# A change to a kernel

A Trainium2 kernel in raw Bass for eight cores. Each change is traced through the code before it is run; then its result is given, and at the end why.

## The inputs

From the reference program:

~~~python
D_MODEL = 2048
BATCH = 4
SEQ = 2048
DEPTH = 1
D_MIX = D_MODEL
HEAD_DIM = 64
D_ATTN = D_MIX // 2
N_Q_HEADS = D_ATTN // HEAD_DIM
N_KV_HEADS = 2
Q_PER_KV = N_Q_HEADS // N_KV_HEADS
D_KV = N_KV_HEADS * HEAD_DIM
WINDOW = 128
BLOCK = WINDOW
D_SGU = D_MIX - D_ATTN
SGU_GROUPS = 8
SGU_GROUP_DIM = D_SGU // SGU_GROUPS
CHUNK = 128
D_IN = D_ATTN + 2 * D_KV + D_ATTN + 3 * D_SGU
EPS = 1e-6
def setup_inputs(seed: int = 0) -> dict:
    key = jax.random.key(seed)
    ks = jax.random.split(key, 14)
    f32 = jnp.float32
    x = jax.random.normal(ks[0], (BATCH, SEQ, D_MODEL), f32)
    c = jax.random.normal(ks[1], (BATCH, D_MODEL), f32)
    norm_g = 1.0 + 0.05 * jax.random.normal(ks[2], (DEPTH, D_MODEL), f32)
    w_ada = 0.5 * D_MODEL ** -0.5 * jax.random.normal(ks[3], (DEPTH, D_MODEL, 3 * D_MODEL), f32)
    b_ada = 0.02 * jax.random.normal(ks[4], (DEPTH, 3 * D_MODEL), f32)
    w_in = D_MODEL ** -0.5 * jax.random.normal(ks[5], (DEPTH, D_MODEL, D_IN), f32)
    attn_sinks = 0.5 * jax.random.normal(ks[6], (DEPTH, N_Q_HEADS), f32)
    sgu_ln_g = 1.0 + 0.05 * jax.random.normal(ks[7], (DEPTH, D_SGU), f32)
    sgu_ln_b = 0.02 * jax.random.normal(ks[8], (DEPTH, D_SGU), f32)
    sgu_w = CHUNK ** -0.5 * jax.random.normal(ks[9], (DEPTH, SGU_GROUPS, CHUNK, CHUNK), f32)
    sgu_b = 1.0 + 0.1 * jax.random.normal(ks[10], (DEPTH, SGU_GROUPS, CHUNK), f32)
    w_out = D_MIX ** -0.5 * jax.random.normal(ks[11], (DEPTH, D_MIX, D_MODEL), f32)
    final_g = 1.0 + 0.05 * jax.random.normal(ks[12], (D_MODEL,), f32)
    return {"x": x, "c": c, "norm_g": norm_g, "w_ada": w_ada, "b_ada": b_ada,
            "w_in": w_in, "attn_sinks": attn_sinks, "sgu_ln_g": sgu_ln_g,
            "sgu_ln_b": sgu_ln_b, "sgu_w": sgu_w, "sgu_b": sgu_b, "w_out": w_out,
            "final_g": final_g}
~~~

## The kernel

This version passes the check below. Parts that the changes do not touch are left out, as marked.

~~~python
import numpy as np
import concourse.bass as bass
import concourse.mybir as mybir
from concourse.bass_utils import run_bass_kernel_spmd
F32 = mybir.dt.float32
BF16 = mybir.dt.bfloat16
U32 = mybir.dt.uint32
ALU = mybir.AluOpType
AF = mybir.ActivationFunctionType
AX = mybir.AxisListType
D = 2048
T = 1024
TH = T + 128
NB = 8
D_IN = 5376
EPS = 1e-6
NCORES = 8
NEG = -1e30
Q0, U0, K0, V0, V1, GA0, VS0, GS0, OUT0 = 0, 8, 16, 17, 18, 19, 27, 35, 43
NU = 32
SC0, SH0, CO0, GT0 = 0, 4, 8, 13
SHM, COM, GTM = 4, 5, 6
SHIFT_AT = {11: 4, 13: 5, 16: 6}
GATE_AT = {23: 0, 28: 1, 30: 2, 33: 3}
OUTS = [(b, h) for h in range(2) for b in range(3)] + [(b, h) for b in range(3, 8) for h in range(2)]
FIN = [max(j for j, o in enumerate(OUTS) if o[0] == b) for b in range(8)]
MIX_AT = {42: 0, 43: 1, 44: 2, 47: 3, 49: 4, 51: 5, 53: 6, 55: 7}
PARTS = [(j, g) for j in range(3) for g in (0, 2, 1, 3, 4, 5, 6, 7)] + [(3, g) for g in (2, 3, 0, 4, 5, 1, 6, 7)]
SUMS = [(j, g) for j, g in PARTS if g >= 2]
def sum_bank(s):
    return (4, 5, 7)[s % 3]
def alike(i):
    return sum((SUMS[k][0] == 0) == (SUMS[i][0] == 0) for k in range(i))
def unit(i):
    half, r = i // 16, i % 16
    return r // 4, 4 * half + r % 4
STEP_POS = [(int(20.5 + 0.7 * k), int((20.5 + 0.7 * k) % 1 * 16)) for k in range(10)]
# ... lines 38 to 40 left out
def steps(g, ends):
    return [k for k, (sg, kc) in enumerate(STEP_POS) if sg == g and (kc == 15) == ends]
def pr(g):
    return g % 2
def done(g):
    return g + 1 if g < 2 else g - 5
def build_nc():
    nc = bass.Bass("TRN2", target_bir_lowering=False)
    def din(name, shape):
        return nc.dram_tensor(name, list(shape), F32, kind="ExternalInput").ap()
    x_d = din("x", [TH, D])
    c_d = din("c", [D])
    ng_d = din("norm_g", [D])
    wada_d = din("w_ada", [D, 3 * D])
    bada_d = din("b_ada", [3 * D])
    win_d = din("w_in", [D, D_IN])
    sink_d = din("sinks", [16])
    lng_d = din("ln_g", [1024])
    lnb_d = din("ln_b", [1024])
    sw_d = din("sgu_w", [8, 128, 128])
    sb_d = din("sgu_b", [1024])
    wout_d = din("w_out", [D, D])
    fg_d = din("final_g", [D])
    mask_d = din("masks", [128, 3 * 128])
    y_d = nc.dram_tensor("y", [T, D], F32, kind="ExternalOutput").ap()
    def shaped(ap, dims):
        if len(dims) == 1:
            return ap
        names = "abcd"[:len(dims)]
        sizes = dict(zip(names, dims))
        return ap.rearrange("p (%s) -> p %s" % (" ".join(names), " ".join(names)), **sizes)
    def own(name, dims, dtype, parts=128):
        n = int(np.prod(dims))
        return shaped(nc.alloc_sbuf_tensor("sb_" + name, [parts, n], dtype)[:, :], dims)
    def arena(name, nbytes):
        return nc.alloc_sbuf_tensor(name, [128, nbytes // 4], F32)
    def part(ar, off, dims, dtype):
        n = int(np.prod(dims)) * (2 if dtype == BF16 else 4)
        base = ar[:, off // 4:(off + n) // 4]
        if dtype == BF16:
            base = base.bitcast(BF16)
        return shaped(base, dims)
# ... lines 83 to 103 left out
    gate_bc = part(gate_a, 0, [D], F32)
# ... lines 105 to 107 left out
    V = own("V", [9, 128], BF16)
    R = own("R", [8, 128], F32)
    WT = own("WT", [8, 128], BF16)
    P = own("P", [3, 4, 132], BF16)
# ... lines 112 to 114 left out
    modrow = part(mrow_a, 0, [2, 512], F32)
# ... lines 116 to 120 left out
    selmat = own("selmat", [128], F32)
# ... lines 122 to 158 left out
    pp = [nc.alloc_psum_tensor("pp%d" % i, [128, 1024], F32) for i in range(4)]
    def pair(i):
        return pp[i][:, :]
    def pair_bf(i):
        return pp[i][:, :].bitcast(BF16).rearrange("p (c t) -> p c t", t=128)
    def bank(i, a=0, b=512, p=(0, 128)):
        return pp[i // 2][p[0]:p[1], (i % 2) * 512 + a:(i % 2) * 512 + b]
    SC = pp[2][:, :].rearrange("p (h k) -> p h k", h=4)
    PT = bank(6).bitcast(BF16)[:, 0:512].rearrange("p (h q) -> p h q", h=4)
    PV = bank(7, 0, 256)
    def sl(i, n=128):
        return slice(i * n, i * n + n)
    def sem(name):
        return nc.alloc_semaphore(name)
    d_c, d_cst, d_w, d_hp, d_gb, d_fg = sem("d_c"), sem("d_cst"), sem("d_w"), sem("d_hp"), sem("d_gb"), sem("d_fg")
    d_x = [sem("d_x%d" % i) for i in range(3)]
    d_ring = [sem("d_ring%d" % i) for i in range(7)]
    d_xd = [sem("d_xd%d" % i) for i in range(3)]
    d_od = [sem("d_od%d" % i) for i in range(3)]
    pe_su, pe_xt, pe_ada, pe_mt, pe_g = sem("pe_setup"), sem("pe_xt"), sem("pe_ada"), sem("pe_modt"), sem("pe_group")
    pe_S, pe_T, pe_PV, pe_mix, pe_sel, pe_o = sem("pe_scores"), sem("pe_ptrans"), sem("pe_pv"), sem("pe_mix"), sem("pe_gatesel"), sem("pe_out")
    act_gr, act_h, dve_ng = sem("act_gaterow"), sem("act_h"), sem("dve_halomask")
    act_su, act_sq, act_ev, act_mr, act_t = sem("act_setup"), sem("act_sq"), sem("act_hT"), sem("act_modrow"), sem("act_tanh")
    act_q, act_u, act_hs, act_k, act_e, act_fs = sem("act_q"), sem("act_u"), sem("act_shift"), sem("act_k"), sem("act_exp"), sem("act_fsq")
    dve_su, dve_xn, dve_ev, dve_mod, dve_h = sem("dve_setup"), sem("dve_xn"), sem("dve_hT"), sem("dve_mod"), sem("dve_h")
    dve_q, dve_k, dve_v, dve_ga, dve_gs, dve_u = sem("dve_q"), sem("dve_k"), sem("dve_v"), sem("dve_ga"), sem("dve_gs"), sem("dve_u")
    dve_hs, dve_cb, dve_us = sem("dve_shift"), sem("dve_corr"), sem("dve_ugate")
    pe_sp, act_sp, dve_sp = sem("pe_part"), sem("act_part"), sem("dve_part")
    dve_bs, dve_ag, dve_ln, pool_gt, dve_mx = sem("dve_bnstats"), sem("dve_bnaggr"), sem("dve_ln"), sem("pool_gate"), sem("dve_mixadd")
    dve_cp, dve_max, dve_rd, act_n, dve_pt, dve_at = sem("dve_sel"), sem("dve_max"), sem("dve_rden"), sem("act_norm"), sem("dve_pt"), sem("dve_attn")
    dve_m, dve_a, dve_fr, dve_o = sem("dve_outmul"), sem("dve_resid"), sem("dve_fsum"), sem("dve_y")
    pool_su, pool_rt, pool_rs, pool_e, pool_ln = sem("pool_setup"), sem("pool_rtmp"), sem("pool_rstd"), sem("pool_eps"), sem("pool_lnrstd")
    pool_mix, pool_ml, pool_a, pool_ft, pool_fr = sem("pool_mix"), sem("pool_mixlast"), sem("pool_resid"), sem("pool_ftmp"), sem("pool_frstd")
    def wcol(dram, c0, n=512):
        return dram[:, c0:c0 + n].rearrange("(k p) n -> p k n", p=128)
    XD = ((act_sq, 9), (dve_xn, 9))
    tiles = [("sc0", 1, ()), ("q0", 0, ()), ("sc1", 3, ()), ("q1", 2, ()),
             ("sc2", 1, ((pe_ada, 1),)), ("sc3", 5, ((act_sq, 9), (pe_su, 4))), ("u0", 4, XD),
             ("u1", 3, ((pe_ada, 2),)), ("sh0", 1, ((pe_ada, 3),)), ("sh1", 5, ((pe_ada, 4),)),
             ("kv", 6, ((dve_sp, 36),)), ("sh2", 1, ((pe_ada, 5),)), ("sh3", 5, ((pe_ada, 6),)),
             ("ga0", 1, ((pe_ada, 7),)), ("ga1", 5, ((pe_ada, 8),)), ("g0", 0, ((pe_ada, 9),)),
# ... lines 200 to 203 left out
    QUARTERED = ("q0", "q1", "u0", "ga0")
# ... lines 205 to 224 left out
    def emptied(e, g):
        if g < U0:
            e.wait_ge(act_q if g == 0 else dve_q, 1)
        elif g < K0:
            e.wait_ge(*((act_u, (g - U0) // 2 + 1) if g % 2 == 0 else (dve_u, (g - U0) // 2 + 1)))
        elif g == K0:
            e.wait_ge(act_k, 2)
            e.wait_ge(dve_k, 2)
        elif g == V0:
            e.wait_ge(act_k, 4)
            e.wait_ge(dve_v, 2)
        elif g == V1:
            e.wait_ge(dve_v, 3)
        elif g < VS0:
            e.wait_ge(dve_ga, g - GA0 + 1)
        elif g < GS0:
            e.wait_ge(dve_ln, g - VS0 + 1)
        elif g < OUT0:
            e.wait_ge(dve_gs, g - GS0 + 1)
        else:
            e.wait_ge(dve_m, 2 * (g - OUT0) + 2)
    def shifted(e, c):
        if c % 3 == 2:
            e.wait_ge(act_hs, c // 3 + 1)
        else:
            e.wait_ge(dve_hs, c + 1 - (c + 1) // 3)
    with nc.Block() as block:
        @block.sync
        def _(e):
            for b in range(9):
                if b >= 3:
                    e.wait_ge(act_sq, b - 2)
                    e.wait_ge(dve_xn, b - 2)
                e.dma_start(out=xs[b % 3], in_=x_d[sl(b), :]).then_inc(d_x[b % 3], 16)
                if b == 2:
                    e.dma_start(out=br[1:2, :], in_=sb_d.unsqueeze(0)).then_inc(d_cst, 16)
                    e.wait_ge(dve_su, 1)
                    e.dma_start(out=bl[0:1, :], in_=lnb_d.unsqueeze(0)).then_inc(d_cst, 16)
                    e.dma_start(out=hp, in_=mask_d[127:128, 0:1].partition_broadcast(128)).then_inc(d_hp, 16)
                    e.dma_start(out=sinkb, in_=sink_d.partition_broadcast(128)).then_inc(d_hp, 16)
            e.wait_ge(pe_ada, CO0 + 5)
            e.dma_start(out=gate_bc, in_=bada_d[2 * D:3 * D].partition_broadcast(128)).then_inc(d_gb, 16)
            e.wait_ge(pe_g, done(OUT0 - 1))
            for b in range(NB):
                if b >= 3:
                    e.wait_ge(d_od[b % 3], 16 * (b // 3))
                if b == 2:
                    e.wait_ge(d_ring[0], tile_at["w3"][1])
                e.dma_start(out=xd[b % 3], in_=x_d[sl(b + 1), :]).then_inc(d_xd[b % 3], 16)
                if b == 2:
                    e.dma_start(out=fg_bc, in_=fg_d.partition_broadcast(128)).then_inc(d_fg, 16)
                if b >= 2:
                    e.wait_ge(dve_o, b - 1)
                    e.dma_start(out=y_d[sl(b - 2), :], in_=xd[(b - 2) % 3]).then_inc(d_od[(b - 2) % 3], 16)
# ... lines 279 to 287 left out
        def _(e):
            def load(name):
                slot, _, free = tile_at[name]
                for s, v in free:
                    e.wait_ge(s, v)
                e.dma_start(out=ring[slot], in_=src_of[name]).then_inc(d_ring[slot], 16)
            def load_quarter(name, j):
                slot, _, free = tile_at[name]
                for s, v in free:
                    e.wait_ge(s, v)
                e.dma_start(out=ring[slot][:, 4 * j:4 * j + 4],
                            in_=src_of[name][:, 4 * j:4 * j + 4]).then_inc(d_quarter[name][j], 16)
# ... lines 300 to 311 left out
            e.memset(ssq, 0.0).then_inc(pool_su, 1)
            e.memset(selmat, 0.0).then_inc(pool_su, 1)
            e.wait_ge(pool_su, 5)
            for i in range(4):
                e.memset(selmat[32 * i:32 * i + 1, :], 1.0).then_inc(pool_su, 1)
            e.wait_ge(pool_su, 9)
            e.memset(mcur, 1.0).then_inc(pool_su, 1)
# ... lines 319 to 325 left out
            e.affine_select(out=mjp, in_=mjp, pattern=[[-1, 128]], compare_op=ALU.is_gt, fill=0.0,
                            base=0, channel_multiplier=1).then_inc(pool_su, 1)
            for b in range(9):
                e.wait_ge(act_sq, b + 1)
                e.tensor_scalar(out=rtmp[:, b:b + 1], in0=ssq[:, b:b + 1], scalar1=1.0 / D, scalar2=EPS,
                                op0=ALU.mult, op1=ALU.add).then_inc(pool_rt, 1)
                e.wait_ge(pool_rt, b + 1)
                e.tensor_tensor(out=rstd[:, b:b + 1], in0=rtmp[:, b:b + 1], in1=mhalf, op=ALU.pow).then_inc(pool_rs, 1)
                if b == 4:
                    e.wait_ge(dve_su, 6)
                    e.affine_select(out=Wtmp, in_=Wtmp, pattern=[[0, 8], [1, 128]], compare_op=ALU.is_ge, fill=0.0,
                                    base=0, channel_multiplier=-1).then_inc(pool_su, 1)
            def gate(t):
                e.wait_ge(act_gr, t + 1)
                e.wait_ge(d_gb, 16)
                o = gate_bc[:, sl(t, 512)]
                e.tensor_tensor(out=o, in0=o, in1=modrow[:, t % 2], op=ALU.add).then_inc(pool_gt, 1)
            for j in range(2, 4):
                load("sc%d" % j)
                load_quarter("q0", j)
                load_quarter("q1", j)
            for j in range(4):
                load_quarter("u0", j)
            for name in ("u1", "sh0", "sh1", "kv", "sh2", "sh3"):
                load(name)
            for j in range(4):
                load_quarter("ga0", j)
            for name in ("ga1", "g0", "vs0", "vs1", "g1"):
                load(name)
            gate(0)
            load("g2")
            for b in range(NB):
                e.wait_ge(dve_ag, b + 1)
                e.tensor_scalar(out=lnst[:, b, 14:15], in0=lnst[:, b, 13:14], scalar1=1.0, scalar2=EPS,
                                op0=ALU.mult, op1=ALU.add).then_inc(pool_e, 1)
                e.wait_ge(pool_e, b + 1)
                e.tensor_tensor(out=lnst[:, b, 15:16], in0=lnst[:, b, 14:15], in1=mhalf, op=ALU.pow).then_inc(pool_ln, 1)
                if b == 1:
                    load("gs0")
                    gate(1)
                if b == 3:
                    load("g3")
                    gate(2)
                if b == 6:
                    load("gs1")
                    gate(3)
            for name in ("w0", "w1", "w2", "w3"):
                load(name)
            def mix(b):
                e.wait_ge(dve_mx, b + 1)
                m = mixb[b % 2].rearrange("p (a b) -> p a b", a=8)
                n = 7 if b == 0 else 8
                e.wait_ge(dve_us, n)
                e.tensor_tensor(out=aT[:, 8:8 + n, sl(b)], in0=m[:, 0:n], in1=aT[:, 8:8 + n, sl(b)],
                                op=ALU.mult).then_inc(pool_mix, 1)
                if b == 0:
                    e.wait_ge(dve_us, 8)
                    e.tensor_tensor(out=aT[:, 15, sl(b)], in0=m[:, 7], in1=aT[:, 15, sl(b)],
                                    op=ALU.mult).then_inc(pool_ml, 1)
            def norm(b):
                e.wait_ge(dve_fr, b + 1)
                e.tensor_scalar(out=frt[:, b:b + 1], in0=fsum[:, b:b + 1], scalar1=1.0 / D, scalar2=EPS,
                                op0=ALU.mult, op1=ALU.add).then_inc(pool_ft, 1)
                e.wait_ge(pool_ft, b + 1)
                e.tensor_tensor(out=frs[:, b:b + 1], in0=frt[:, b:b + 1], in1=mhalf, op=ALU.pow).then_inc(pool_fr, 1)
            mix(0)
            for j, (b, h) in enumerate(OUTS):
# ... lines 393 to 398 left out
                for i in range(2):
                    n, bt = 2 * j + i, 2 * h + i
                    if n < 31:
                        e.wait_ge(dve_m, n + 1)
                        e.tensor_tensor(out=xd[b % 3][:, sl(bt, 512)], in0=xd[b % 3][:, sl(bt, 512)], in1=tmp[n % 2],
                                        op=ALU.add).then_inc(pool_a, 1)
            norm(7)
        @block.scalar
        def _(e):
            def copy(out, in_, scale=1.0):
                return e.activation(out=out, in_=in_, func=AF.Copy, scale=scale)
            e.dma_start(out=c16, in_=c_d.rearrange("(k p) -> k p", p=128)).then_inc(d_c, 16)
            e.dma_start(out=b48, in_=bada_d.rearrange("(k p) -> k p", p=128)).then_inc(d_c, 16)
            e.dma_start(out=ng16, in_=ng_d.rearrange("(k p) -> k p", p=128)).then_inc(d_c, 16)
            e.dma_start(out=lg8, in_=lng_d.rearrange("(k p) -> k p", p=128)).then_inc(d_c, 16)
            e.dma_start(out=Wnat, in_=sw_d.rearrange("g t s -> t g s")).then_inc(d_w, 16)
            e.wait_ge(dve_su, 2)
            e.activation(out=tT, in_=cT, func=AF.Tanh, scale=0.5).then_inc(act_su, 1)
            e.wait_ge(pool_su, 4)
            def square(b):
                e.wait_ge(d_x[b % 3], 16 * (b // 3 + 1))
                if b >= 1:
                    e.wait_ge(act_sq, b)
                e.activation(out=sq, in_=xs[b % 3], func=AF.Square, accum_out=ssq[:, b:b + 1]).then_inc(act_sq, 1)
            def mod_row(m, rows, src):
                e.wait_ge(pe_ada, rows)
                if m >= 2:
                    e.wait_ge(*((pe_mt, m - 1) if m < GTM + 2 else (pool_gt, m - GTM - 1)))
                copy(modrow[:, m % 2], src).then_inc(act_mr, 1)
            def scale(j):
                e.wait_ge(dve_mod, 2 * j + 2)
                if j == 0:
                    e.wait_ge(dve_ev, 9)
                    e.wait_ge(act_ev, 9)
                c = 4 * j + 3
                copy(hT[:, c], hT[:, c], geff[:, c:c + 1]).then_inc(act_h, 1)
            def add_shift(c):
                e.wait_ge(dve_mod, 9)
                e.wait_ge(pe_g, done(V1))
                e.activation(out=hT[:, c], in_=hT[:, c], func=AF.Identity, bias=modT[:, c:c + 1]).then_inc(act_hs, 1)
            def first_part(g):
                for h in range(2):
                    e.wait_ge(pe_sp, 2 * SUMS.index((0, g)) + h + 1)
                    copy(acc[g - 2][:, sl(h, 512)], bank(sum_bank(2 * SUMS.index((0, g)) + h)), 0.125).then_inc(act_sp, 1)
            square(0)
            for b in range(9):
                if b < 8:
                    square(b + 1)
                e.wait_ge(pe_xt, b + 1)
                copy(hT[:, 0:8, sl(b)], pair_bf(b % 2)[:, 0:8, :]).then_inc(act_ev, 1)
                if b == 6:
                    e.wait_ge(pool_su, 16)
                    copy(WT, Wtmp, 0.5).then_inc(act_su, 1)
                if b == 7:
                    mod_row(0, SC0 + 1, bank(6))
            scale(0)
            e.wait_ge(pe_su, 4)
            copy(R.rearrange("p a b -> p (a b)"), pair(2), 0.5).then_inc(act_su, 1)
            for j in range(1, 4):
                if j == 1:
# ... lines 459 to 466 left out
            e.wait_ge(pe_g, done(0))
            copy(qT[:, 0], pair(0), 0.125).then_inc(act_q, 1)
            for g in range(U0, GA0):
                if g % 2 == 0 and g < K0:
                    e.wait_ge(pe_g, done(g))
                    copy(aT[:, g], pair(pr(g))).then_inc(act_u, 1)
                if g == K0:
                    e.wait_ge(pe_g, done(K0))
                    for half in range(2):
                        copy(kdup[64 * half:64 * half + 64, 0, 128:TH], pp[pr(K0)][0:64, :]).then_inc(act_k, 1)
                if g == V0:
                    e.wait_ge(pe_g, done(V0))
                    for half in range(2):
                        copy(kdup[64 * half:64 * half + 64, 0, 0:128], bank(2 * pr(V0), 0, 128, p=(0, 64))).then_inc(act_k, 1)
            mod_row(SHM, SH0 + 4, bank(6))
            for c in range(2, 16, 3):
                add_shift(c)
            mod_row(COM, CO0 + 5, bank(4))
            def exps(i):
                if 1 <= i <= NU:
                    e.wait_ge(dve_rd, i)
                    for k in range(4):
                        e.activation(out=P[:, (i - 1) % 3, k, 0:128], in_=P[:, (i - 1) % 3, k, 0:128], func=AF.Copy,
                                     scale=rden[:, (i - 1) % 3, k:k + 1]).then_inc(act_n, 1)
                if i >= NU:
                    return
                e.wait_ge(dve_max, i + 1)
                if i >= 3:
                    e.wait_ge(pe_T, i - 2)
                    e.wait_ge(dve_rd, i - 2)
                for k in range(4):
                    e.activation(out=P[:, i % 3, k, 0:129], in_=SC[:, k, 0:129], func=AF.Exp,
                                 bias=nmax[:, i % 3, k:k + 1], accum_out=den[:, i % 3, k:k + 1]).then_inc(act_e, 1)
            tan = 0
            for g in range(GA0, OUT0):
                for k in steps(g, False):
                    if g not in GATE_AT or STEP_POS[k][1] <= 9:
                        exps(k)
                if g in GATE_AT:
                    t = GATE_AT[g]
                    mod_row(GTM + t, GT0 + t + 1, bank(2 * (1 - pr(g))))
                    e.wait_ge(pe_sel, t + 1)
                    copy(modrow[:, t % 2], bank(2 * (1 - pr(g)) + 1), 0.5).then_inc(act_gr, 1)
                    for k in steps(g, False):
                        if STEP_POS[k][1] > 9:
                            exps(k)
                if g < VS0 or g >= GS0:
                    e.wait_ge(pe_g, done(g))
                    e.wait_ge(dve_ga, min(tan, 8))
                    if tan >= 9:
                        e.wait_ge(dve_us, tan - 8)
                    e.activation(out=tnh, in_=pair(pr(g)), func=AF.Tanh, scale=0.5).then_inc(act_t, 1)
                    tan += 1
                for k in steps(g, True):
                    exps(k)
# ... lines 522 to 535 left out
        def _(e):
            def tt(out, in0, in1, op):
                return e.tensor_tensor(out=out, in0=in0, in1=in1, op=op)
            def cp(out, in_):
                return e.tensor_copy(out=out, in_=in_)
            def ts(out, in0, s1, s2, op0, op1):
                return e.tensor_scalar(out=out, in0=in0, scalar1=s1, scalar2=s2, op0=op0, op1=op1)
            def stt(out, in0, s, in1, op0, op1):
                return e.scalar_tensor_tensor(out=out, in0=in0, scalar=s, in1=in1, op0=op0, op1=op1)
# ... lines 545 to 552 left out
            e.wait_ge(act_su, 1)
            stt(cs, tT, 1.0, cT, ALU.add, ALU.mult).then_inc(dve_su, 1)
            e.wait_ge(dve_su, 4)
            cp(cact[:, :, 4], cs).then_inc(dve_su, 1)
            def normal(b):
                e.wait_ge(pool_rs, b + 1)
                if b >= 2:
                    e.wait_ge(pe_xt, b - 1)
                ts(xn[b % 2], xs[b % 3], rstd[:, b:b + 1], None, ALU.mult, ALU.bypass).then_inc(dve_xn, 1)
# ... lines 562 to 574 left out
            e.wait_ge(d_hp, 32)
            ts(negp, hp, -1.0, -NEG, ALU.add, ALU.mult).then_inc(dve_su, 1)
            def scale(j):
                c0 = 16 + 4 * j
                e.wait_ge(pe_mt, j + 1)
                stt(modT[:, c0:c0 + 4], bank(6, c0, c0 + 4), 0.5, badaT[:, c0:c0 + 4], ALU.mult, ALU.add).then_inc(dve_mod, 1)
                e.wait_ge(dve_mod, 2 * j + 1)
                stt(geff[:, 4 * j:4 * j + 4], modT[:, c0:c0 + 4], 1.0, ngT[:, 4 * j:4 * j + 4],
                    ALU.add, ALU.mult).then_inc(dve_mod, 1)
                e.wait_ge(dve_mod, 2 * j + 2)
                e.wait_ge(act_ev, 9)
                e.wait_ge(dve_ev, 9)
                for c in range(4 * j, 4 * j + 3):
                    ts(hT[:, c], hT[:, c], geff[:, c:c + 1], None, ALU.mult, ALU.bypass).then_inc(dve_h, 1)
            def add_part(j, g):
                last = SUMS.index((j - 1, g))
                for h in range(2):
                    e.wait_ge(pe_sp, 2 * SUMS.index((j, g)) + h + 1)
                    e.wait_ge(act_sp if j == 1 else dve_sp, 2 * alike(last) + h + 1)
                    a = acc[g - 2][:, sl(h, 512)]
                    stt(qT[:, g, sl(h, 512)] if j == 3 else a, bank(sum_bank(2 * SUMS.index((j, g)) + h)), 0.125, a, ALU.mult,
                        ALU.add).then_inc(dve_sp, 1)
            scale(0)
            scale(1)
# ... lines 599 to 606 left out
            for g in range(U0, GA0):
                if g % 2 == 1 and g < K0:
                    e.wait_ge(pe_g, done(g))
                    cp(aT[:, g], pair(pr(g))).then_inc(dve_u, 1)
                if g == K0:
                    e.wait_ge(pe_g, done(K0))
                    for half in range(2):
                        cp(kdup[64 * half:64 * half + 64, 1, 128:TH], pp[pr(K0)][64:128, :]).then_inc(dve_k, 1)
                if g == V0:
                    e.wait_ge(pe_g, done(V0))
                    for half in range(2):
                        cp(kdup[64 * half:64 * half + 64, 1, 0:128], bank(2 * pr(V0), 0, 128, p=(64, 128))).then_inc(dve_k, 1)
                    ts(V[:, 0:4].rearrange("p a b -> p (a b)"), bank(2 * pr(V0) + 1), 0.5, None, ALU.mult,
                       ALU.bypass).then_inc(dve_v, 1)
                    e.wait_ge(act_k, 4)
                    ts(V[:, 8], bank(2 * pr(V0), 128, 256), 0.5, None, ALU.mult, ALU.bypass).then_inc(dve_v, 1)
                if g == V1:
                    e.wait_ge(pe_g, done(V1))
                    ts(V[:, 4:8].rearrange("p a b -> p (a b)"), bank(2 * pr(V1)), 0.5, None, ALU.mult,
                       ALU.bypass).then_inc(dve_v, 1)
            e.wait_ge(pe_mt, SHM + 1)
            stt(modT[:, 0:16].rearrange("p (j m) -> p j m", j=4), bank(6, 0, 16).rearrange("p (m j) -> p j m", j=4), 0.5,
                badaT[:, 0:16].rearrange("p (j m) -> p j m", j=4), ALU.mult, ALU.add).then_inc(dve_mod, 1)
            e.wait_ge(dve_mod, 9)
            cp(shc[:, :, 4], modT[:, 0:16]).then_inc(dve_mod, 1)
            e.wait_ge(pe_g, done(V1))
            for c in range(16):
                if c % 3 != 2:
                    ts(hT[:, c], hT[:, c], modT[:, c:c + 1], None, ALU.add, ALU.bypass).then_inc(dve_hs, 1)
            e.wait_ge(pe_mt, COM + 1)
            terms = bank(7, 32, 52).rearrange("p (m j) -> p j m", j=5)
            ts(qb.rearrange("p (j m) -> p j m", j=2), terms[:, 1:3], 0.125, None, ALU.mult, ALU.bypass).then_inc(dve_cb, 1)
# ... lines 639 to 646 left out
            for g in range(2):
                ts(kdup[:, g], kdup[:, g], kb[:, g:g + 1], None, ALU.add, ALU.bypass).then_inc(dve_cb, 1)
            for c in range(8):
                ts(qT[:, c], qT[:, c], qb[:, c:c + 1], None, ALU.add, ALU.bypass).then_inc(dve_cb, 1)
            e.wait_ge(dve_v, 3)
            stt(V, bank(6, 0, 128).unsqueeze(1).broadcast_to([128, 9, 128]), 0.5, V, ALU.mult, ALU.add).then_inc(dve_cb, 1)
            mcur_b = mcur.bitcast(U32).unsqueeze(1).broadcast_to([128, 4, 128])
            mjc_b = mjc.unsqueeze(1).broadcast_to([128, 4, 128])
            mjp_b = mjp.unsqueeze(1).broadcast_to([128, 4, 128])
            def select_max(i):
                ghp, n = unit(i)
                e.wait_ge(pe_S, i + 1)
                if n == 0:
                    ts(SC[:, :, 0:128], SC[:, :, 0:128], negp, None, ALU.add, ALU.bypass).then_inc(dve_ng, 1)
                    e.wait_ge(dve_ng, ghp + 1)
                e.copy_predicated(out=SC[:, :, 0:128], mask=mcur_b, data=SC[:, :, 128:256]).then_inc(dve_cp, 1)
                e.wait_ge(dve_cp, 2 * i + 1)
                s4 = 4 * ghp
                cp(SC[:, :, 128:129].rearrange("p (a b) o -> p a b o", a=2),
                   sinkb[:, s4:s4 + 4].rearrange("p (b a) -> p a b", a=2).unsqueeze(3)).then_inc(dve_cp, 1)
                e.wait_ge(dve_cp, 2 * i + 2)
                if i >= 3:
                    e.wait_ge(act_e, 4 * (i - 2))
                e.tensor_reduce(out=nmax[:, i % 3], in_=SC[:, :, 0:129], axis=AX.X, op=ALU.max,
                                negate=True).then_inc(dve_max, 1)
            def invert(i):
                e.wait_ge(act_e, 4 * i + 4)
                if i >= 3:
                    e.wait_ge(act_n, 4 * (i - 2))
                e.reciprocal(out=rden[:, i % 3], in_=den[:, i % 3]).then_inc(dve_rd, 1)
            def split(i):
                e.wait_ge(pe_T, i + 1)
                if i >= 2:
                    e.wait_ge(pe_PV, i - 1)
                tt(PTc[:, i % 2], PT, mjc_b, ALU.mult).then_inc(dve_pt, 1)
                tt(PTp[:, i % 2], PT, mjp_b, ALU.mult).then_inc(dve_pt, 1)
            def gated(i):
                ghp, n = unit(i)
                e.wait_ge(pe_PV, i + 1)
                e.wait_ge(dve_ga, 2 * ghp + 2)
                o = aT[:, 2 * ghp:2 * ghp + 2, sl(n)]
                tt(o, PV.rearrange("p (c q) -> p c q", c=2), o, ALU.mult).then_inc(dve_at, 1)
            def attend(s):
                if 0 <= s - 1 < NU:
                    invert(s - 1)
                if s < NU:
                    select_max(s)
                if 0 <= s - 3:
                    gated(s - 3)
                if 0 <= s - 2 < NU:
                    split(s - 2)
            def mix_add(g):
                b = MIX_AT[g]
                e.wait_ge(pe_mix, b + 1)
                if b == 1:
                    e.wait_ge(dve_us, 8)
                if b >= 2:
                    e.wait_ge(pool_mix, b - 1)
                    e.wait_ge(pool_ml, 1)
                p = 1 - pr(g)
                for c in range(8):
                    m = stt(mixb[b % 2][:, sl(c)], pp[p][:, sl(c)], lgT[:, c:c + 1], R[:, c], ALU.mult, ALU.add)
                m.then_inc(dve_mx, 1)
            tan = 0
            for g in range(GA0, OUT0):
                for k in steps(g, False):
                    if g not in MIX_AT or STEP_POS[k][1] <= 4:
# ... lines 714 to 719 left out
                if g < VS0:
                    c = g - GA0
                    tan += 1
                    e.wait_ge(act_t, tan)
                    stt(aT[:, c], tnh, 1.0, pair(pr(g)), ALU.add, ALU.mult).then_inc(dve_ga, 1)
                elif g < GS0:
                    b = g - VS0
                    e.wait_ge(pe_g, done(g))
                    for h in range(2):
                        e.bn_stats(out=lnst[:, b, 6 * h:6 * h + 6], in_=bank(2 * pr(g) + h)).then_inc(dve_bs, 1)
                    e.wait_ge(dve_bs, 2 * b + 2)
                    e.bn_aggr(out=lnst[:, b, 12:14], in_=lnst[:, b, 0:12]).then_inc(dve_ag, 1)
                    e.wait_ge(pool_ln, b + 1)
                    ts(vn[:, b], pair(pr(g)), lnst[:, b, 12:13], lnst[:, b, 15:16], ALU.subtract, ALU.mult).then_inc(dve_ln, 1)
                else:
                    c = g - GS0
                    tan += 1
                    e.wait_ge(act_t, tan)
                    stt(tnh, tnh, 1.0, pair(pr(g)), ALU.add, ALU.mult).then_inc(dve_gs, 1)
                    e.wait_ge(dve_gs, c + 1)
                    stt(aT[:, 8 + c], aT[:, 8 + c], ub[:, c:c + 1], tnh, ALU.add, ALU.mult).then_inc(dve_us, 1)
                for k in steps(g, True):
                    attend(k)
            def out_scale(j, i):
                n, bt = 2 * j + i, 2 * OUTS[j][1] + i
                e.wait_ge(pe_o, n + 1)
                e.wait_ge(pool_gt, 4)
                if n >= 2:
                    e.wait_ge(pool_a, n - 1)
                tt(tmp[n % 2], bank(2 * pr(OUT0 + j) + i), gate_bc[:, sl(bt, 512)], ALU.mult).then_inc(dve_m, 1)
            def norm_sum(b):
                e.wait_ge(act_fs, 2 * FIN[b] + 2)
                e.tensor_reduce(out=fsum[:, b:b + 1], in_=fss[:, b], axis=AX.X, op=ALU.add).then_inc(dve_fr, 1)
            for j in range(16):
                for f in range(NB):
                    if FIN[f] == j - 1:
                        norm_sum(f)
                if OUT0 + j in MIX_AT:
                    mix_add(OUT0 + j)
# ... lines 759 to 768 left out
            e.wait_ge(dve_m, 32)
            tt(xd[1][:, sl(3, 512)], xd[1][:, sl(3, 512)], tmp[1], ALU.add).then_inc(dve_a, 1)
            norm_sum(7)
            e.wait_ge(pool_fr, 8)
# ... lines 773 to 776 left out
        def _(e):
            def mm(out, lhs, rhs, start, stop):
                return e.matmul(out, lhsT=lhs, rhs=rhs, start=start, stop=stop)
            def tile(name):
                slot, count, _ = tile_at[name]
                if name not in QUARTERED:
                    e.wait_ge(d_ring[slot], count)
                return ring[slot]
# ... lines 785 to 791 left out
            e.wait_ge(dve_su, 3)
            def row(name, lhs, b, j=0, first=True, last=True):
                w = tile(name)
                for kc in range(16):
                    r = 32 * (kc % 4)
                    m = mm(bank(b, 0, 256 if name == "kv" else 512, p=(r, r + 32)), lhs[:, kc, 4 - j:36 - j], w[:, kc],
                           first and kc < 4, last and kc >= 12)
                m.then_inc(pe_ada, 1)
            def cols(m, b, col, n):
                e.wait_ge(act_mr, m + 1)
                for c in range(4):
                    i = mm(bank(b, col + n * c, col + n * c + n), modrow[:, m % 2, sl(c)], sel[:, 0:n], True, True)
                return i
            def scale_row(j):
                if j >= 1:
                    e.wait_ge(dve_mod, 2 * j - 1)
                row("sc%d" % j, cact, 6)
            def scale_cols(j):
                cols(j, 6, 16 + 4 * j, 1).then_inc(pe_mt, 1)
            for b in range(9):
                e.wait_ge(dve_xn, b + 1)
# ... lines 813 to 837 left out
            def part_of(j, g):
# ... lines 839 to 841 left out
                for h in range(2):
                    s = 2 * n + h
                    b = sum_bank(s) if g >= 2 else 2 * g + h
                    if g >= 2 and s >= 3:
                        m = (s - 3) // 2
                        e.wait_ge(dve_sp if SUMS[m][0] else act_sp, 2 * alike(m) + (s - 3) % 2 + 1)
                    for kc in range(4 * j, 4 * j + 4):
                        e.wait_ge(*((dve_h, 3 * j + kc % 4 + 1) if kc % 4 < 3 else (act_h, j + 1)))
                        m = mm(bank(b), w[:, kc, sl(g % 4)], hT[:, kc, 128 + h * 512:640 + h * 512],
                               kc == 0 or g >= 2 and kc % 4 == 0, kc == 15 or g >= 2 and kc % 4 == 3)
# ... lines 852 to 865 left out
            def scores(i):
# ... lines 867 to 873 left out
                for c in range(2):
                    for r in range(2):
                        rows = slice(64 * r, 64 * r + 64)
                        m = mm(SC[:, 2 * r + c, :], qT[rows, c0 + c, sl(n)], kdup[rows, g, n * 128:n * 128 + 256],
                               True, True)
                m.then_inc(pe_S, 1)
            def turn(i):
                e.wait_ge(act_n, 4 * i + 4)
                if i >= 1:
                    e.wait_ge(dve_pt, 2 * i)
                for k in range(4):
                    t = e.transpose(out=PT[:, k, :], in_=P[:, i % 3, k, 0:128], identity=ident)
                t.then_inc(pe_T, 1)
            def values(i):
                ghp, n = unit(i)
                g = ghp // 2
                e.wait_ge(dve_pt, 2 * i + 2)
                if i >= 1:
                    e.wait_ge(dve_at, i)
                for kb, src in ((0, PTp), (1, PTc)):
                    for r in range(2):
                        m = mm(PV[64 * r:64 * r + 64, :], V[:, n + kb, 64 * g:64 * g + 64],
                               src[:, i % 2, 2 * r:2 * r + 2].rearrange("p a b -> p (a b)"), kb == 0, kb == 1)
                m.then_inc(pe_PV, 1)
            def attend(s):
                if 0 <= s - 3:
                    values(s - 3)
                if 0 <= s - 2 < NU:
                    turn(s - 2)
                if s < NU:
                    scores(s)
            def terms():
                e.wait_ge(dve_mod, 9)
                cols(COM, 7, 32, 5)
                for g in range(2):
                    for half in range(2):
                        mm(bank(7, 56 + g, 57 + g, p=(64 * half, 64 * half + 64)),
                           modrow[:, COM % 2, 64 * g:64 * g + 64], sel[:, 0:1], True, True)
                mm(bank(6, 0, 128), selmat, modrow[:, COM % 2, 128:256], True, True).then_inc(pe_mt, 1)
            def beside(g, kc):
                if g == GA0 and kc == 4:
                    terms()
                if g in GATE_AT and kc == 9:
                    emptied(e, g - 1)
                    row("g%d" % GATE_AT[g], cact, 2 * (1 - pr(g)))
                for k in steps(g, kc == 15):
                    if kc == STEP_POS[k][1]:
                        attend(k)
                if g in GATE_AT and kc == 13:
                    t = GATE_AT[g]
                    e.wait_ge(act_mr, GTM + t + 1)
                    mm(bank(2 * (1 - pr(g)) + 1), selmat, modrow[:, t % 2], True, True).then_inc(pe_sel, 1)
                if g in MIX_AT and kc == (4 if g < OUT0 else 12):
                    b, p = MIX_AT[g], 1 - pr(g)
                    emptied(e, g - 1)
                    for c in range(8):
                        m = mm(pp[p][:, sl(c)], vn[:, b, sl(c)], WT[:, c], True, True)
                    m.then_inc(pe_mix, 1)
            def begin(g):
                emptied(e, g - 8 if g < U0 + 2 else g - 2)
                if g - 1 in GATE_AT:
                    e.wait_ge(act_gr, GATE_AT[g - 1] + 1)
                if g - 1 in MIX_AT:
                    e.wait_ge(dve_mx, MIX_AT[g - 1] + 1)
            def fm(g, name, j):
                w = tile(name)
                begin(g)
                for kc in range(16):
                    if name in QUARTERED and j == 0 and kc % 4 == 0:
                        e.wait_ge(d_quarter[name][kc // 4], 16)
                    if g == GA0:
                        shifted(e, kc)
                    for h in range(2):
                        m = mm(bank(2 * pr(g) + h), w[:, kc, sl(j)], hT[:, kc, 128 + h * 512:640 + h * 512],
                               kc == 0, kc == 15)
                    if kc < 15:
                        beside(g, kc)
                m.then_inc(pe_g, 1)
                beside(g, 15)
            def shift_row(g):
                if g in SHIFT_AT:
                    j = SHIFT_AT[g] - SH0
                    if j == 0:
                        e.wait_ge(dve_mod, 7)
                    row("sh%d" % j, cact, 6, j, j == 0, False)
# ... lines 959 to 968 left out
            def vblock(b, out):
                for kc in range(16):
                    m = mm(out, hT[:, kc, sl(b)], w[:, kc, 128:256], kc == 0, kc == 15)
                return m
# ... lines 973 to 981 left out
            m.then_inc(pe_g, 1)
            cols(SHM, 6, 0, 4).then_inc(pe_mt, 1)
            e.wait_ge(dve_mod, 10)
            e.wait_ge(dve_sp, 36)
# ... lines 986 to 1005 left out
            for j, (b, h) in enumerate(OUTS):
                g = OUT0 + j
                begin(g)
                e.wait_ge(dve_at, 13 + b if b < 4 else 25 + b)
                if j == 0:
                    for k0, k1 in ((0, 8), (8, 15), (15, 16)):
# ... lines 1012 to 1015 left out
                        for t in range(2):
# ... lines 1017 to 1021 left out
                            if k1 == 16:
                                m.then_inc(pe_o, 1)
                else:
                    for t in range(2):
                        w = tile("w%d" % (2 * h + t))
                        for kc in range(16):
# ... lines 1028 to 1030 left out
                            if t == 0 and kc < 15:
                                beside(g, kc)
                        m.then_inc(pe_o, 1)
                beside(g, 15)
    return nc
_MASKS = None
def _masks(has_prev):
    j = np.arange(128)[:, None]
    i = np.arange(128)[None, :]
    mp = (j > i).astype(np.float32)
    mc = (j <= i).astype(np.float32)
    m0 = mp * (1.0 if has_prev else 0.0)
    return np.ascontiguousarray(np.stack([m0, mp, mc], axis=1).reshape(128, 3 * 128))
def kernel(x, c, norm_g, w_ada, b_ada, w_in, attn_sinks, sgu_ln_g, sgu_ln_b, sgu_w, sgu_b, w_out, final_g):
    x = np.asarray(x, np.float32)
    B, S, _ = x.shape
# ... lines 1047 to 1080 left out
~~~

## The check

Each version is built for the chip and then run in the instruction-level simulator with its race detector on. The run must end, and the outputs must be finite and agree with the reference within bounds. A version can fail by a data race, a semaphore race, a deadlock, NaN or inf, wrong values, a read of memory that it has not written, or a refusal by the build. The simulator fills memory that was never written with NaN and refuses most reads of bytes that still belong to an earlier tile.

## Change 1, to the kernel above

~~~diff
--- before.py
+++ after.py
@@ -62,6 +62,7 @@
     wout_d = din("w_out", [D, D])
     fg_d = din("final_g", [D])
     mask_d = din("masks", [128, 3 * 128])
+    gsum_d = nc.dram_tensor("gsum", [4, D], F32, kind="Internal").ap()
     y_d = nc.dram_tensor("y", [T, D], F32, kind="ExternalOutput").ap()
     def shaped(ap, dims):
         if len(dims) == 1:
@@ -176,15 +177,16 @@
     d_xd = [sem("d_xd%d" % i) for i in range(3)]
     d_od = [sem("d_od%d" % i) for i in range(3)]
     pe_su, pe_xt, pe_ada, pe_mt, pe_g = sem("pe_setup"), sem("pe_xt"), sem("pe_ada"), sem("pe_modt"), sem("pe_group")
-    pe_S, pe_T, pe_PV, pe_mix, pe_sel, pe_o = sem("pe_scores"), sem("pe_ptrans"), sem("pe_pv"), sem("pe_mix"), sem("pe_gatesel"), sem("pe_out")
-    act_gr, act_h, dve_ng = sem("act_gaterow"), sem("act_h"), sem("dve_halomask")
+    pe_S, pe_T, pe_PV, pe_mix, pe_o = sem("pe_scores"), sem("pe_ptrans"), sem("pe_pv"), sem("pe_mix"), sem("pe_out")
+    act_h, dve_ng, d_gs = sem("act_h"), sem("dve_halomask"), sem("d_gatesum")
+    d_gr = [sem("d_gaterow%d" % i) for i in range(2)]
     act_su, act_sq, act_ev, act_mr, act_t = sem("act_setup"), sem("act_sq"), sem("act_hT"), sem("act_modrow"), sem("act_tanh")
     act_q, act_u, act_hs, act_k, act_e, act_fs = sem("act_q"), sem("act_u"), sem("act_shift"), sem("act_k"), sem("act_exp"), sem("act_fsq")
     dve_su, dve_xn, dve_ev, dve_mod, dve_h = sem("dve_setup"), sem("dve_xn"), sem("dve_hT"), sem("dve_mod"), sem("dve_h")
     dve_q, dve_k, dve_v, dve_ga, dve_gs, dve_u = sem("dve_q"), sem("dve_k"), sem("dve_v"), sem("dve_ga"), sem("dve_gs"), sem("dve_u")
     dve_hs, dve_cb, dve_us = sem("dve_shift"), sem("dve_corr"), sem("dve_ugate")
     pe_sp, act_sp, dve_sp = sem("pe_part"), sem("act_part"), sem("dve_part")
-    dve_bs, dve_ag, dve_ln, pool_gt, dve_mx = sem("dve_bnstats"), sem("dve_bnaggr"), sem("dve_ln"), sem("pool_gate"), sem("dve_mixadd")
+    dve_bs, dve_ag, dve_ln, dve_mx = sem("dve_bnstats"), sem("dve_bnaggr"), sem("dve_ln"), sem("dve_mixadd")
     dve_cp, dve_max, dve_rd, act_n, dve_pt, dve_at = sem("dve_sel"), sem("dve_max"), sem("dve_rden"), sem("act_norm"), sem("dve_pt"), sem("dve_attn")
     dve_m, dve_a, dve_fr, dve_o = sem("dve_outmul"), sem("dve_resid"), sem("dve_fsum"), sem("dve_y")
     pool_su, pool_rt, pool_rs, pool_e, pool_ln = sem("pool_setup"), sem("pool_rtmp"), sem("pool_rstd"), sem("pool_eps"), sem("pool_lnrstd")
@@ -262,8 +264,11 @@
                     e.dma_start(out=bl[0:1, :], in_=lnb_d.unsqueeze(0)).then_inc(d_cst, 16)
                     e.dma_start(out=hp, in_=mask_d[127:128, 0:1].partition_broadcast(128)).then_inc(d_hp, 16)
                     e.dma_start(out=sinkb, in_=sink_d.partition_broadcast(128)).then_inc(d_hp, 16)
-            e.wait_ge(pe_ada, CO0 + 5)
-            e.dma_start(out=gate_bc, in_=bada_d[2 * D:3 * D].partition_broadcast(128)).then_inc(d_gb, 16)
+            for t in range(4):
+                e.wait_ge(act_mr, GTM + t + 1)
+                e.dma_start(out=gsum_d[:, sl(t, 512)], in_=modrow[0:128:32, t % 2]).then_inc(d_gr[t % 2], 16)
+            e.wait_ge(d_gs, 64)
+            e.dma_start(out=gate_bc, in_=gsum_d[0].partition_broadcast(128)).then_inc(d_gb, 16)
             e.wait_ge(pe_g, done(OUT0 - 1))
             for b in range(NB):
                 if b >= 3:
@@ -335,11 +340,14 @@
                     e.wait_ge(dve_su, 6)
                     e.affine_select(out=Wtmp, in_=Wtmp, pattern=[[0, 8], [1, 128]], compare_op=ALU.is_ge, fill=0.0,
                                     base=0, channel_multiplier=-1).then_inc(pool_su, 1)
-            def gate(t):
-                e.wait_ge(act_gr, t + 1)
-                e.wait_ge(d_gb, 16)
-                o = gate_bc[:, sl(t, 512)]
-                e.tensor_tensor(out=o, in0=o, in1=modrow[:, t % 2], op=ALU.add).then_inc(pool_gt, 1)
+            def gate_sum(i):
+                if i == 0:
+                    e.wait_ge(d_gr[0], 32)
+                    e.wait_ge(d_gr[1], 32)
+                else:
+                    e.wait_ge(d_gs, 16 * i)
+                e.dma_start(out=gsum_d[0:1], in_=bada_d[2 * D:3 * D].unsqueeze(0) if i == 0 else gsum_d[i:i + 1],
+                            accum_op=ALU.add).then_inc(d_gs, 16)
             for j in range(2, 4):
                 load("sc%d" % j)
                 load_quarter("q0", j)
@@ -352,7 +360,6 @@
                 load_quarter("ga0", j)
             for name in ("ga1", "g0", "vs0", "vs1", "g1"):
                 load(name)
-            gate(0)
             load("g2")
             for b in range(NB):
                 e.wait_ge(dve_ag, b + 1)
@@ -362,13 +369,15 @@
                 e.tensor_tensor(out=lnst[:, b, 15:16], in0=lnst[:, b, 14:15], in1=mhalf, op=ALU.pow).then_inc(pool_ln, 1)
                 if b == 1:
                     load("gs0")
-                    gate(1)
                 if b == 3:
                     load("g3")
-                    gate(2)
                 if b == 6:
+                    gate_sum(0)
+                if b == 7:
+                    gate_sum(1)
                     load("gs1")
-                    gate(3)
+            gate_sum(2)
+            gate_sum(3)
             for name in ("w0", "w1", "w2", "w3"):
                 load(name)
             def mix(b):
@@ -423,8 +432,8 @@
             def mod_row(m, rows, src):
                 e.wait_ge(pe_ada, rows)
                 if m >= 2:
-                    e.wait_ge(*((pe_mt, m - 1) if m < GTM + 2 else (pool_gt, m - GTM - 1)))
-                copy(modrow[:, m % 2], src).then_inc(act_mr, 1)
+                    e.wait_ge(*((pe_mt, m - 1) if m < GTM + 2 else (d_gr[m % 2], 16)))
+                copy(modrow[:, m % 2], src, 0.5 if m >= GTM else 1.0).then_inc(act_mr, 1)
             def scale(j):
                 e.wait_ge(dve_mod, 2 * j + 2)
                 if j == 0:
@@ -505,8 +514,6 @@
                 if g in GATE_AT:
                     t = GATE_AT[g]
                     mod_row(GTM + t, GT0 + t + 1, bank(2 * (1 - pr(g))))
-                    e.wait_ge(pe_sel, t + 1)
-                    copy(modrow[:, t % 2], bank(2 * (1 - pr(g)) + 1), 0.5).then_inc(act_gr, 1)
                     for k in steps(g, False):
                         if STEP_POS[k][1] > 9:
                             exps(k)
@@ -698,6 +705,9 @@
             def mix_add(g):
                 b = MIX_AT[g]
                 e.wait_ge(pe_mix, b + 1)
+                if b == 0:
+                    e.wait_ge(d_gr[0], 32)
+                    e.wait_ge(d_gr[1], 32)
                 if b == 1:
                     e.wait_ge(dve_us, 8)
                 if b >= 2:
@@ -743,7 +753,7 @@
             def out_scale(j, i):
                 n, bt = 2 * j + i, 2 * OUTS[j][1] + i
                 e.wait_ge(pe_o, n + 1)
-                e.wait_ge(pool_gt, 4)
+                e.wait_ge(d_gb, 16)
                 if n >= 2:
                     e.wait_ge(pool_a, n - 1)
                 tt(tmp[n % 2], bank(2 * pr(OUT0 + j) + i), gate_bc[:, sl(bt, 512)], ALU.mult).then_inc(dve_m, 1)
@@ -919,10 +929,6 @@
                 for k in steps(g, kc == 15):
                     if kc == STEP_POS[k][1]:
                         attend(k)
-                if g in GATE_AT and kc == 13:
-                    t = GATE_AT[g]
-                    e.wait_ge(act_mr, GTM + t + 1)
-                    mm(bank(2 * (1 - pr(g)) + 1), selmat, modrow[:, t % 2], True, True).then_inc(pe_sel, 1)
                 if g in MIX_AT and kc == (4 if g < OUT0 else 12):
                     b, p = MIX_AT[g], 1 - pr(g)
                     emptied(e, g - 1)
@@ -932,7 +938,7 @@
             def begin(g):
                 emptied(e, g - 8 if g < U0 + 2 else g - 2)
                 if g - 1 in GATE_AT:
-                    e.wait_ge(act_gr, GATE_AT[g - 1] + 1)
+                    e.wait_ge(act_mr, GTM + GATE_AT[g - 1] + 1)
                 if g - 1 in MIX_AT:
                     e.wait_ge(dve_mx, MIX_AT[g - 1] + 1)
             def fm(g, name, j):
~~~

### Trace

**Step 1. The diff in order.**
- `gsum_d`: a new DRAM tensor [4, 2048] F32, kind Internal.
- Semaphores: `pe_sel`, `act_gr`, `pool_gt` go; `d_gs` and `d_gr[0..1]` come (three out, three in).
- Sync: the `bada_d` broadcast into `gate_bc` goes. Four DMAs from `modrow[0:128:32, t % 2]` to `gsum_d` come, then a broadcast of `gsum_d[0]` after `d_gs` 64.
- Pool: `gate(t)` goes. `gate_sum(i)`, an accumulating DRAM DMA, is called at b = 6, at b = 7 and twice after the loop; `gs1` loads at b = 7.
- Scalar: `mod_row` waits on `d_gr` for m = 8, 9 and scales by 0.5 from `GTM` on. The `pe_sel` wait and second copy go.
- Vector: `mix_add(0)` waits for both `d_gr` at 32; `out_scale` waits for `d_gb` 16.
- Tensor: the `selmat` matmul at kc 13 goes; `begin` waits on `act_mr` instead of `act_gr`.

**Step 2. Is the arithmetic the same?** `row("g%d", ...)` puts the kc % 4 = i partial sum on partitions 32i to 32i+31, through `lhs[:, kc, 4:36]`. `cp(cact[:, :, 4], cs)` fills the first of those columns, so the partial row is on partition 32i. Formerly `selmat`, with ones on rows 0, 32, 64, 96, summed those four rows; the copy halved the result, and Pool added `bada_d[2D:3D]`. Now the copy halves, rows 0, 32, 64, 96 go to `gsum_d` rows 0 to 3, and row 0 gains bada, row 1, row 2, row 3. That is bada + 0.5 × sum. For m = 0 to 5 the scale stays 1.0. The other rows of each 32 never enter. Values agree up to rounding order.

**Step 3. Shapes and operand rules.** The source `modrow[0:128:32, t % 2]` is 4 partitions by 512, and the destination `gsum_d[:, sl(t, 512)]` is [4, 512]. The partition step of 32 sits in the leading dim. The Trainium skill's DMA page makes whole-partition steps mis-address only in a non-leading dim; the skill's one-row rule for dim 0, on its SBUF page, is for compute engines. The copy is F32 to F32, legal from sync.

The accumulate has [1, 2048] on both sides: `bada_d[2 * D:3 * D].unsqueeze(0)` for i = 0, `gsum_d[i:i + 1]` for i = 1 to 3. The DMA page ties DMA accumulation to the GpSimd queue, which is where it is issued. `gsum_d[0]` is 1-D of 2048, the same form as the slice that `partition_broadcast` took before. Whether the builder takes a stepped partition slice is not shown; nothing printed forbids it.

**Step 4. Reuse of `modrow` slots: can a DMA still be reading when Scalar overwrites?**
- t = 0: m = 6, slot 0, waits `pe_mt` 5. The `pe_mt` count is 4 from the scales, 5 from SHM (slot 0), 6 from the end of `terms()` (slot 1). The SHM reader of slot 0 is finished.
- t = 1: m = 7, slot 1, waits `pe_mt` 6, after the COM reads.
- t = 2: m = 8, slot 0, waits `d_gr[0]` 16. Only the t = 0 DMA can have raised it, since the t = 2 DMA waits for `act_mr` 9, the increment of this very copy.
- t = 3: m = 9, slot 1, waits `d_gr[1]` 16, by the same argument with `act_mr` 10.

Each wait needs the full 16 of one DMA, and the two users of each semaphore never overlap. No partial-count mixing is possible.

**Step 5. `act_mr` numbers.** `mod_row(m)` makes `act_mr` m + 1, so t = 0..3 give 7..10, equal to `GTM + t + 1`. Sync and `begin` both use that. In `begin(g)` for g = 24, 29, 31, 34, the group writes the pair holding the gate row in bank `2 * (1 - pr(g - 1))`. Its only reader is now the `mod_row` copy, and its second bank has no other gate reader since the `pe_sel` copy went. The PSUM hand-over is closed by `act_mr`.

**Step 6. The accumulate chain in DRAM.** The skill warns that an accumulate holds nothing between its read and write of the destination, so another write to those bytes can be lost. `gate_sum(0)` waits `d_gr[0]` 32 and `d_gr[1]` 32: all four row writes have landed, so no row is read unwritten. `gate_sum(1)` waits `d_gs` 16, `gate_sum(2)` 32, `gate_sum(3)` 48. One accumulate is in flight at a time. Sync waits 64 before reading row 0. Every pair is ordered by a completion count, not by the queue.

**Step 7. Can Pool stall in a cycle?** At b = 6 Pool has passed `dve_ag` 7 (group 33) and has issued the `pool_ln` 7 increment before `gate_sum(0)`. It then waits on the t = 3 DMA. That needs `act_mr` 10, which needs `pe_ada` 17 (row g3 inside group 33 at kc 9, loaded at b = 3) and `d_gr[1]` 16 (the t = 1 DMA from group 28). Vector's `vn[:, 6]` needs `pool_ln` 7, already given. Nothing there needs `pool_ln` 8.

Then b = 7 gets `dve_ag` 8 from group 34, whose `begin` needs `act_mr` 10 only. `gate_sum(1)` comes after `pool_ln` 8. `gs1` now loads during group 34 or later and is first needed at group GS0 + 4 = 39; its own free conditions are among left-out lines, unchanged. `gate_sum(2)` and `(3)` come before the `w` loads, which may block long, so `d_gs` 64 does not hang on them.

**Step 8. Sync order.** After the x loads, sync waits `act_mr` 7 to 10, `d_gs` 64, then `pe_g` of group 42 and the `xd` loads. Those loads were already after group 42, and nothing producing `d_gs` waits on `xd`. No cycle.

**Step 9. Does `gate_bc` lose an ordering?** The old DMA waited `pe_ada` 13. `act_mr` 7 follows `pe_ada` 14, so the new write is later than the old wait allowed. Any earlier tenant of `gate_a` is covered at least as well, and the region was held until the end before too. The reader `out_scale` waits `d_gb` 16, raised by one DMA.

**Step 10. Does `mrow_a` lose one?** The arena's other views are left out. The old protection came from Pool's `gate(3)`; now the readers are sync DMAs. `mix_add(0)` gained `d_gr[0]` 32 and `d_gr[1]` 32 ahead of its writes to `mixb`, and later Vector and Pool steps follow it. `out_scale` waits on `d_gb`, which follows `d_gs` 64 and therefore all `d_gr`. `xd` loads follow the same wait on sync. Each printed later writer has an order behind the reads.

**Step 11. Removed names.** `pe_sel`, `act_gr` and `pool_gt` vanish from every printed place. `selmat` still serves `terms()`. SBUF use does not grow.

**Step 12. Weighing.** No certain fault was found. The riskiest new access is the DMA read of `modrow` against the later Scalar copy, closed by `(d_gr[m % 2], 16)`; the next is the accumulate on `gsum_d[0:1]`, closed by `e.wait_ge(d_gs, 16 * i)`. The remaining doubt is builder acceptance of the stepped partition slice or the DRAM accumulate, and unseen aliases of `mrow_a`. The forecast is a pass.

Verdict before the run: it passes the check (chance of passing: 86 in 100).

### Result

The version passed the check. It also gave the right result on a Trainium2 chip.

## Why change 1 passed

A near version failed with a semaphore race:

~~~text
SemaphoreRace: Activation (I-747) waits for semaphore $134 d_gaterow >= 16, which can be met by SP (I-73) (incremented it to 16) and also by SP (I-75) (incremented it to 32): on hardware the wait may pass after either.
~~~

From that version to this one:

~~~diff
--- before.py
+++ after.py
@@ -179,5 +179,6 @@
     pe_su, pe_xt, pe_ada, pe_mt, pe_g = sem("pe_setup"), sem("pe_xt"), sem("pe_ada"), sem("pe_modt"), sem("pe_group")
     pe_S, pe_T, pe_PV, pe_mix, pe_o = sem("pe_scores"), sem("pe_ptrans"), sem("pe_pv"), sem("pe_mix"), sem("pe_out")
-    act_h, dve_ng, d_gr, d_gs = sem("act_h"), sem("dve_halomask"), sem("d_gaterow"), sem("d_gatesum")
+    act_h, dve_ng, d_gs = sem("act_h"), sem("dve_halomask"), sem("d_gatesum")
+    d_gr = [sem("d_gaterow%d" % i) for i in range(2)]
     act_su, act_sq, act_ev, act_mr, act_t = sem("act_setup"), sem("act_sq"), sem("act_hT"), sem("act_modrow"), sem("act_tanh")
     act_q, act_u, act_hs, act_k, act_e, act_fs = sem("act_q"), sem("act_u"), sem("act_shift"), sem("act_k"), sem("act_exp"), sem("act_fsq")
@@ -266,5 +267,5 @@
             for t in range(4):
                 e.wait_ge(act_mr, GTM + t + 1)
-                e.dma_start(out=gsum_d[:, sl(t, 512)], in_=modrow[0:128:32, t % 2]).then_inc(d_gr, 16)
+                e.dma_start(out=gsum_d[:, sl(t, 512)], in_=modrow[0:128:32, t % 2]).then_inc(d_gr[t % 2], 16)
             e.wait_ge(d_gs, 64)
             e.dma_start(out=gate_bc, in_=gsum_d[0].partition_broadcast(128)).then_inc(d_gb, 16)
@@ -342,5 +343,6 @@
             def gate_sum(i):
                 if i == 0:
-                    e.wait_ge(d_gr, 64)
+                    e.wait_ge(d_gr[0], 32)
+                    e.wait_ge(d_gr[1], 32)
                 else:
                     e.wait_ge(d_gs, 16 * i)
@@ -431,5 +433,5 @@
                 e.wait_ge(pe_ada, rows)
                 if m >= 2:
-                    e.wait_ge(*((pe_mt, m - 1) if m < GTM + 2 else (d_gr, 16 * (m - GTM - 1))))
+                    e.wait_ge(*((pe_mt, m - 1) if m < GTM + 2 else (d_gr[m % 2], 16)))
                 copy(modrow[:, m % 2], src, 0.5 if m >= GTM else 1.0).then_inc(act_mr, 1)
             def scale(j):
@@ -705,5 +707,6 @@
                 e.wait_ge(pe_mix, b + 1)
                 if b == 0:
-                    e.wait_ge(d_gr, 64)
+                    e.wait_ge(d_gr[0], 32)
+                    e.wait_ge(d_gr[1], 32)
                 if b == 1:
                     e.wait_ge(dve_us, 8)
~~~

The riskiest point is Scalar's reuse of `modrow`. The DMA for t = 0 reads slot 0, and `mod_row` with m = 8 rewrites that slot. The kept order is `(d_gr[m % 2], 16)`: only the t = 0 DMA can bring `d_gr[0]` to 16, because the t = 2 DMA waits for `act_mr` 9, which this copy itself raises. Slot 1 works alike with m = 9 and `act_mr` 10.

In the near version all four DMAs raised one `d_gr`. The DMA for t = 1 waits only for `act_mr` 8, not for the completion of t = 0. The message shows this: Activation's wait for 16 can be met by I-73 or I-75, which by their counts of 16 and 32 are the t = 0 and t = 1 DMAs.

The deciding rule is in the message and in the Trainium skill's DMA page: two in-flight DMAs sharing a semaphore can meet a count before the earlier one has finished. By that page, if k is 4 for the [4, 512] access, each issue adds 12 at once, so two give 24, past 16. Slot 0 could then be overwritten while it is being read; that outcome on a chip was not run.

The accumulates into `gsum_d[0:1]` are kept apart by `e.wait_ge(d_gs, 16 * i)`, each waiting for the previous one.

The trace in hindsight. Step 4 decided it: one DMA alone can meet each reuse wait, and it says "No partial-count mixing is possible", which is what the near version lacked. Step 6 closes the accumulate chain.

Step 7 has one false phrase: group 34's `begin` "needs `act_mr` 10 only". It also calls `emptied(e, 32)`, a wait for `dve_ln` 6; that needs `pool_ln` 6, already given, so its conclusion stands.

Step 10 rested on left-out lines about what shares `mrow_a`, and step 7 on the unseen free conditions of `gs1`. The result settles step 12's doubts on the stepped partition slice and the DRAM accumulate: the build took both and the values were right, on the chip as well.

To carry over. Where DMAs that read alternating buffer slots replace an engine's reads, check that the wait guarding each slot's reuse cannot pass before that slot's own DMA has completed, for instance with one semaphore per slot.
